# A change to a kernel

A Trainium2 kernel in Tile. Each change is traced through the code before it is run; then its result is given, and at the end why.

## The inputs

From the reference program:

~~~python
D_MODEL = 1024
BATCH = 1
SEQ = 1024
DEPTH = 1
DEC_BATCH = 8
DEC_SEQ = 4
PAST_LEN = 8192
PAGE_SIZE = 128
D_MIX = D_MODEL
HEAD_DIM = 64
A_HEADS = 6
B_HEADS = 6
C_HEADS = 4
A_WIDTH = A_HEADS * HEAD_DIM
B_WIDTH = B_HEADS * HEAD_DIM
C_WIDTH = C_HEADS * HEAD_DIM
A_DECAY_LORA = 32
A_AAA_LORA = 32
A_GATE_LORA = 64
A_COLS = 3 * A_WIDTH + A_DECAY_LORA + A_AAA_LORA + A_GATE_LORA
A_SPLITS = (A_WIDTH, 2 * A_WIDTH, 3 * A_WIDTH, 3 * A_WIDTH + A_DECAY_LORA, 3 * A_WIDTH + A_DECAY_LORA + A_AAA_LORA)
B_QKV = 3 * B_WIDTH
B_COLS = B_QKV + 2 * B_HEADS + B_WIDTH
C_COLS = 4 * C_WIDTH
IN_COLS = A_COLS + B_COLS + C_COLS
CONV_K = 4
CHUNK = 64
FF_HIDDEN = ((8 * D_MODEL // 3 + 255) // 256) * 256
N_ADA = 6
RMS_EPS = 1e-6
L2_EPS = 1e-6
GN_EPS = 64e-5
kernel_name = 'hybrid_rwkv7_gdn_hgrn2_adaln_step'
~~~

The reference program's inputs, by name, type and shape:

~~~text
x_prompt: float32 [1, 1024, 1024]
x_sample: float32 [8, 4, 1024]
c_prompt: float32 [1, 1024]
c_sample: float32 [8, 1024]
state_rwkv_shift: float32 [1, 8, 1024]
state_rwkv: float32 [1, 8, 6, 64, 64]
state_gdn_conv: float32 [1, 8, 3, 1152]
state_gdn: float32 [1, 8, 6, 64, 64]
state_hgrn: float32 [1, 8, 4, 64, 64]
w_ada: float32 [1, 1024, 6144]
b_ada: float32 [1, 6144]
norm_mix_w: float32 [1, 1024]
w_in: float32 [1, 1024, 3852]
rwkv_mu: float32 [1, 1280]
rwkv_w0: float32 [1, 384]
rwkv_w2: float32 [1, 32, 384]
rwkv_a0: float32 [1, 384]
rwkv_a2: float32 [1, 32, 384]
rwkv_g2: float32 [1, 64, 384]
rwkv_k_k: float32 [1, 384]
rwkv_k_a: float32 [1, 384]
rwkv_r_k: float32 [1, 6, 64]
rwkv_ln_w: float32 [1, 384]
rwkv_ln_b: float32 [1, 384]
gdn_conv_w: float32 [1, 4, 1152]
gdn_A_log: float32 [1, 6]
gdn_dt_bias: float32 [1, 6]
gdn_norm_w: float32 [1, 64]
hgrn_lb_logits: float32 [1, 256]
hgrn_norm_w: float32 [1, 64]
w_out: float32 [1, 1024, 1024]
norm_ffn_w: float32 [1, 1024]
w_ffn_in: float32 [1, 1024, 5632]
w_ffn_out: float32 [1, 2816, 1024]
final_norm_w: float32 [1024]
~~~

## The kernel

This version passes the check below. Parts that the changes do not touch are left out, as marked.

~~~python
import itertools
import contextlib
import heapq
import math
from contextlib import ExitStack
import numpy as np
import concourse.bass as bass
import concourse.tile as tile
from concourse import mybir
from concourse._compat import with_exitstack
F32 = mybir.dt.float32
F32R = mybir.dt.float32r
# ... lines 13 to 15 left out
PSUM = bass.MemoryType.PSUM
DRAM = bass.MemoryType.DRAM
P = 128
TP = 1024
NQ = 8
TQ = 4
TS = NQ * TQ
T = TP + TS
TH = T + NQ
CH = 64
NC = 17
TW = NC * CH
KT = 8
KH = 4
# ... lines 30 to 35 left out
SEGS = ((0, 6), (6, 12), (12, 17))
CHUNKS = ((0, 384), (384, 768), (768, 1056))
CHUNKS_A = ((0, 384), (384, 768), (768, 1064))
HW = 264
# ... lines 40 to 44 left out
NITS = 2
NIX = 2
NSL = 12
NKP = 24
NS3 = 3
NRAW = 10
LOW = 5000
HIGH = 1000
GATES = 3
# ... lines 54 to 66 stand in the diff
    n = 0
    def add(name, cnt=1):
        nonlocal n
        cols[name] = n
        n += cnt
    add("norm_mix", KT)
    add("norm_ffn", KT)
# ... lines 74 to 76 left out
    for g in range(3):
        for nm in ("mu_r", "mu_k", "mu_v", "w0", "a0", "k_k", "k_a", "r_k", "ln_w", "ln_b"):
# ... lines 79 to 117 left out
    same = ((s // TQ) == (t // TQ)) & (s < TS) & (t < TS)
# ... lines 119 to 144 left out
def fl(ap):
    return ap.rearrange("p a b -> p (a b)")
# ... lines 147 to 158 left out
        self.ops = []
# ... lines 160 to 169 left out
    def rearrange(self, *a, **k):
        return self._do("rearrange", *a, **k)
# ... lines 172 to 188 left out
class Op:
    __slots__ = ("i", "eng", "fn", "args", "kw", "pre", "succ", "npre", "hold", "lat", "ready", "prio", "cols", "wait", "dense", "new", "tiles",
# ... lines 191 to 196 left out
class Plan:
# ... lines 198 to 201 left out
        self.ops = []
# ... lines 203 to 206 left out
        self.off = 0
        self.masks = {}
        self.label = ""
        self.params = {}
    def tile(self, pool, shape, dt, tag, bufs=1, like=None):
# ... lines 212 to 232 left out
    def cover(self, v):
        ap = v.ap
        sp = self.space[v.t.tag]
        if sp == "ps":
            return 0, 128, 1
        if sp == "dr":
            p0, p1, off, dims = 0, 1, ap.offset, ap.ap
        else:
            ps = ap.ap[0][0]
            p0, off = divmod(ap.offset, ps)
# ... lines 243 to 259 left out
    def record(self, eng, fn, args, kw):
        o = Op()
        o.i = len(self.ops)
        o.eng, o.fn, o.args, o.kw = eng, fn, args, kw
        o.pre, o.succ, o.new, o.tiles = {}, [], [], []
        o.label = self.label
        o.prio = self.off
        o.after = o.next = None
        vs = [a for a in args if isinstance(a, View)] + [a for a in kw.values() if isinstance(a, View)]
        wr = []
        if isinstance(args[0], View):
            wr = [args[0]]
            vs = vs[1:]
# ... lines 273 to 282 left out
    def priority(self, n):
        self.off -= n
        yield
        self.off += n
    def glue(self, ops):
        a = ops[0]
        for o, n in zip(ops, ops[1:]):
            o.next = n
            for p, kind in n.pre.items():
                if p not in ops:
                    self.dep(a, p, kind)
            for t in n.tiles:
                if t not in a.tiles:
                    a.tiles.append(t)
                    t.ops.append(a)
    def after(self, p, o):
        self.dep(o, p, 1)
    def dep(self, o, p, kind):
        if p is not o and o.pre.get(p, 0) < kind:
            o.pre[p] = kind
    def touch(self, o, v, write):
        t = v.t
        if t.first is None:
            t.first = o
            o.new.append(t)
        if t not in o.tiles:
            o.tiles.append(t)
            t.left += 1
            t.ops.append(o)
# ... lines 312 to 320 left out
        if write:
# ... lines 322 to 327 left out
            t.writes.append((p0, p1, m, o))
        else:
            t.reads.append((p0, p1, m, o))
    def cost(self, o):
# ... lines 332 to 337 left out
        o.dense = False
        e = o.eng
        if e == "tensor":
            lhs, rhs = o.args[1], o.args[2]
            n = size(out)
            K = ap(lhs).shape[0]
# ... lines 344 to 353 stand in the diff
                o.hold = 2 * n / 2.4 + 2
                o.load = M / 2.4
            elif r:
                o.hold = max(M, n) / 2.4 + 3 if n >= 256 else max(M / 1.2, n / .6)
            elif K <= 32 and M <= 32:
# ... lines 359 to 364 stand in the diff
                o.hold = 2 * max(M, n) / 1.2 + 5
        elif e == "sync":
            o.hold = 675 if len(ap(out).shape) > 3 or (isinstance(o.args[1], View) and o.args[1].ap.ap[0][0] == 0) else 500
            n = size(out) * ap(out).shape[0] if self.in_sbuf(out) else size(o.args[1]) * ap(o.args[1]).shape[0]
            o.lat = 4 * n
        elif e == "scalar":
            if o.fn == "preload_act_table_set":
                o.hold = 1300
            else:
                n = size(out)
                o.hold = (51 if isp(o.args[1]) else 93) + n / 1.2
                if any(isinstance(o.kw.get(k), View) for k in ("scale", "bias")):
                    o.hold += 94
        elif e == "vector":
            n = size(out)
            c = sum(1 for a in list(o.args[1:]) + list(o.kw.values()) if isinstance(a, View) and size(a) == 1)
            if o.fn == "tensor_reduce":
                n = size(o.args[1])
            o.hold = 69 + n * 1.042 + 60 * c
            if o.fn in ("tensor_scalar", "tensor_copy", "memset") and not isp(o.args[1] if o.fn != "memset" else out):
                o.hold = 69 + n * .521 + 60 * c
        else:
            n = size(out)
            o.hold = {"tensor_tensor": 60 + 2.33 * n, "tensor_scalar": 100 + 3.5 * n, "tensor_copy": 120 + 3.3 * n,
                      "memset": 35 + .83 * n}[o.fn]
    def in_sbuf(self, v):
        return isinstance(v, View) and self.space[v.t.tag] != "dr"
    def order(self):
        ops = self.ops
        for o in ops:
            o.succ = []
            o.npre = len(o.pre)
            o.ready = 0
            for t in o.new:
                t.left, t.end, t.slot = len(t.ops), 0, None
        for o in ops:
# ... lines 401 to 407 stand in the diff
            for t in o.new:
                queue.setdefault(t.tag, []).append(t)
        given = {g for gs in self.gifts.values() for g in gs}
        free = {tag: [(0, s) for s in range(len(p)) if (tag, s) not in given] for tag, p in self.phys.items()}
        for f in free.values():
            heapq.heapify(f)
# ... lines 414 to 420 left out
        warm = {}
        warm2 = {}
        PH = int(self.params.get("ph", 4))
# ... lines 424 to 426 left out
        run, RUN = 0, int(self.params.get("run", 0))
        slack, slack2, slack3 = (self.params.get(x, d) for x, d in (("slack", 200), ("slack2", 400), ("slack3", 3000)))
        seq = []
        for o in ops:
            wait[o] = len(o.tiles)
# ... lines 432 to 434 left out
        def grant(tag):
            q, f = queue[tag], free[tag]
            while f and head[tag] < len(q):
# ... lines 438 to 441 left out
                for o in t.ops:
# ... lines 443 to 445 left out
        for o in ops:
            if o.npre == 0 and not o.tiles:
# ... lines 448 to 450 left out
        n = len(ops)
        while len(seq) < n:
            best = None
            for e in ENG:
                if avail[e] or e == "tensor" and full:
                    tm = clock[e]
                elif pend[e]:
# ... lines 458 to 465 left out
            while pend[e] and pend[e][0][0] <= tm:
                r, i, o = heapq.heappop(pend[e])
                heapq.heappush(full if e == "tensor" and o.dense else avail[e], (key(o), i, o))
            src = avail[e]
            if forced:
                key_ = (key(forced), forced.i, forced)
                src = avail[e] if key_ in avail[e] else full
# ... lines 473 to 475 left out
            elif e == "tensor" and full:
# ... lines 477 to 485 left out
                if not src or must or 0 < run < RUN or full[0] < src[0]:
                    src = full
# ... lines 488 to 490 left out
            _, _, o = heapq.heappop(src)
# ... lines 492 to 498 left out
            hold = o.hold
            if e == "tensor":
                k = int(tm // TICK)
                if warm.get(k - 1, 0) < WARM:
                    hold = hold * 2
# ... lines 504 to 554 left out
class Step:
    def __init__(self, ctx, tc):
        self.nc = Plan(tc, {"sb": ctx.enter_context(tc.tile_pool(name="sb", bufs=1)),
                            "ps": ctx.enter_context(tc.tile_pool(name="ps", bufs=1, space=PSUM)),
                            "dr": ctx.enter_context(tc.tile_pool(name="dr", bufs=1, space=DRAM))})
        self.msk = self.nc.tile("sb", [P, NRES], F32, "msk")
    def sl(self, dt=F32):
# ... lines 562 to 568 left out
    def raw(self, dt=F32):
        return self.nc.tile("sb", [P, 387], dt, "raw", NRAW, self.msk[:, 0:387])
    def act(self, dt=F32R):
        return self.nc.tile("sb", [P, TH], dt, "act", 16)
    def small(self, n, dt=F32, bufs=4, tag=None):
        return self.nc.tile("sb", [P, n], dt, tag or f"sm{n}", bufs)
    def tq(self):
        return self.nc.tile("sb", [P, NQ, CH], F32, "tq", 1)
    def psd(self):
        return self.nc.tile("ps", [P, 512], F32, "psd", 2)
    def psm(self):
        return self.nc.tile("ps", [P, 512], F32, "psm", 2)
    def psg(self):
        return self.nc.tile("ps", [P, 512], F32, "psg", 2)
    def psc(self):
        return self.nc.tile("ps", [P, 512], F32, "psc", 2)
    def load_consts(self, par, masks, lora):
# ... lines 586 to 593 left out
        x = self.raw()[:, 0:2 * P]
        nc.sync.dma_start(x, masks[:, NRES:NRES + 2 * P])
        nc.scalar.copy(self.blocks, x)
# ... lines 597 to 602 left out
    def p(self, name, n=1, off=0):
        c = PC[name] + off
        return self.par[:, c:c + n]
    def np(self, name):
        c = PC[name] - PC["mu_r0"]
        return self.npar[:, c:c + 1]
    def m(self, name):
# ... lines 610 to 617 stand in the diff
            self.tp = self.psg()
            for i, a in enumerate(arrs):
                self.nc.tensor.transpose(self.tp[0:w, P * i:P * i + P], a[:, c * CH:c * CH + w], self.m("ident"))
        o = CH * (c % 2)
        return self.tp[o:o + CH, 0:P * len(arrs)].rearrange("p (a h d) -> p a h d", h=2, d=CH)
    def headsum(self, x, n, which="bones", alloc=None):
        o = 0 if which == "bones" else P
        ps = (alloc or self.psm)()
        xs = [self.sl(F32R)[:, 0:n] for i in (0, 1)]
        self.split(*xs, x, self.nc.gpsimd)
        for i in (0, 1):
            self.nc.tensor.matmul(ps[:, 0:n], self.blocks[:, o:o + P], xs[i], start=i == 0, stop=i == 1)
# ... lines 630 to 647 left out
    def invert(self, tt, nc_):
# ... lines 649 to 663 left out
        nc.sync.dma_start(fl(x)[0:np_], self.masks[0:np_, o:o + 256])
        with nc.priority(SUBHI):
            for j in range(31):
# ... lines 667 to 669 left out
                xv = x[0:np_, 0:m, j:j + 1].broadcast_to([np_, m, ni])
                nc.vector.tensor_tensor(tq[0:np_, 0:m, 0:ni], nv, xv, op=ALU.mult)
# ... lines 672 to 675 left out
        tv = tb.rearrange("(h b c) m g i -> h b c (m g) i", h=2, b=2)
        ts = self.nc.tile("sb", [P, 6, 32], F32, "its", NITS)
# ... lines 678 to 706 left out
    def raw_a(self):
        rp = [self.raw() for _ in SEGS]
        self.nc.gpsimd.memset(rp[0][:, 0:1], 0.0)
        return rp
    def evac_a(self, rp):
        nc = self.nc
        def f(si, ps):
            r = rp[si]
            if si < 2:
                nc.scalar.copy(r[:, 1:385], ps[:, 0:384])
                nc.gpsimd.tensor_copy(rp[si + 1][:, 0:1], r[:, 384:385])
            else:
                nc.scalar.copy(r[:, 1:257], ps[:, 0:256])
                sv = r[:, 257:297].rearrange("p (q i) -> p q i", i=5)
                nc.scalar.copy(sv[:, :, 1:5], ps[:, 256:288].rearrange("p (q i) -> p q i", i=TQ))
                nc.scalar.copy(sv[:, :, 0:1], ps[:, 288:296].rearrange("p (q i) -> p q i", i=1))
        return f
# ... lines 724 to 756 left out
    def seg_a(self, g, si, rps, Ss, st0, outs):
# ... lines 758 to 764 left out
        nbt, kt, v, tt, bon, ka_, rt = (self.kp()[:, 0:n] for _ in range(7))
        dl = self.small(6, tag="dl", bufs=6)
# ... lines 767 to 769 left out
        self.sigmoid(sg, pw[:, 0:n], self.np(f"w0{g}"))
# ... lines 771 to 792 left out
        if si == 2:
            dls = self.small(NQ, tag="dls", bufs=2)
            nc.gpsimd.tensor_copy(dls, ep[:, n - CH + 3:n - CH + TS:TQ])
# ... lines 796 to 799 left out
        nc.vector.tensor_tensor(ka_, kk, ex, op=ALU.mult)
        ka = ex
        nc.gpsimd.tensor_tensor(ka, kk, aa, op=ALU.mult)
        nc.vector.scalar_tensor_tensor(nbt, ka, -1.0, em, op0=ALU.mult, op1=ALU.mult)
        pm = self.psm()
        for c in range(nch):
            sl = slice(c * CH, (c + 1) * CH)
            self.mm2(pm[:, sl], nbt[:, sl], ka_[:, sl], True, True)
# ... lines 808 to 816 left out
        nc.vector.tensor_tensor(kt, k, em, op=ALU.mult)
        nc.vector.tensor_tensor(rt, r, ep, op=ALU.mult)
# ... lines 819 to 821 left out
        yield
        next(inv, None)
        yield
        S = self.state0(Ss)
        yt = self.s3()[:, 0:n]
        for c in range(nch):
# ... lines 828 to 868 stand in the diff
                if c0 + c == 15:
                    nc.sync.dma_start(outs[0], S)
            else:
                self.sample_out(yo, red, 32)
            nc.scalar.copy(yt[:, sl], yo)
        pm = self.headsum(yt, n, "bmean", self.psg)
# ... lines 875 to 878 left out
        pv = self.headsum(sq, n, "bmean", self.psg)
# ... lines 880 to 882 left out
        pg = self.psg()
# ... lines 884 to 886 left out
        nc.sync.dma_start(outs[2][si], yc[:, 0:n1])
        Ss.append(S)
        yield
    def sample_state(self, xs, st0):
        nc = self.nc
        s0 = self.nc.tile("sb", [P, NQ, CH], F32, "s0", 1)
        nc.sync.dma_start(s0, st0)
        self.s0 = s0
        pq = self.psg()
        m = TS * len(xs)
# ... lines 897 to 904 stand in the diff
        rs = (slice(0, P),) if len(xs) == 2 else (slice(0, TS), slice(CH, CH + TS))
        for r in rs:
            nc.vector.tensor_tensor(tq[r], pq[r].rearrange("p (q d) -> p q d", d=CH), sel[r], op=ALU.mult)
            nc.vector.tensor_reduce(red[r], tq[r].rearrange("p q d -> p d q"), axis=mybir.AxisListType.X, op=ALU.add)
        return red
    def sample_out(self, yo, red, off):
        idt = self.m("ident")
        for h in (0, 1):
            r = slice(CH * h + off, CH * h + off + TS)
            self.nc.tensor.matmul(yo[CH * h:CH * h + CH, 0:TS], red[r], idt[r, r], start=False, stop=True)
    def sample_update(self, prods, dec, out, decay_all):
# ... lines 916 to 925 stand in the diff
        if decay_all:
            nc.vector.tensor_tensor(s0, s0, puv, op=ALU.add)
            nc.vector.tensor_tensor(s0, s0, d3, op=ALU.mult)
        else:
            nc.vector.tensor_tensor(s0, s0, d3, op=ALU.mult)
            nc.vector.tensor_tensor(s0, s0, puv, op=ALU.add)
        nc.sync.dma_start(out, s0)
    def raw_b(self, cst):
        rp = [self.raw() for _ in SEGS]
        self.nc.gpsimd.memset(rp[0][:, 0:3], 0.0)
        sv = rp[2][:, 259:315].rearrange("p (q i) -> p q i", i=7)
        self.nc.sync.dma_start(sv[:, :, 0:3], cst)
        return rp
    def evac_b(self, rp):
        nc = self.nc
        def f(si, ps):
            r = rp[si]
            if si < 2:
                nc.scalar.copy(r[:, 3:387], ps[:, 0:384])
                nc.gpsimd.tensor_copy(rp[si + 1][:, 0:3], r[:, 384:387])
            else:
                nc.scalar.copy(r[:, 3:259], ps[:, 0:256])
                sv = r[:, 259:315].rearrange("p (q i) -> p q i", i=7)
                nc.scalar.copy(sv[:, :, 3:7], ps[:, 256:288].rearrange("p (q i) -> p q i", i=TQ))
        return f
    def conv_out(self, rp, out):
        nc = self.nc
        cb = self.small(27, tag="cb", bufs=2)
        nc.gpsimd.tensor_copy(cb[:, 0:3], rp[2][:, 256:259])
        sv = rp[2][:, 259:315].rearrange("p (q i) -> p q i", i=7)
        nc.gpsimd.tensor_copy(cb[:, 3:27].rearrange("p (q i) -> p q i", i=3), sv[:, :, 4:7])
        nc.sync.dma_start(out, cb)
    def evac_gates(self, gd):
# ... lines 959 to 962 left out
        ar = slice(32, 38)
        nc.scalar.activation(nA[ar], self.p("A_log")[ar], AF.Exp)
        def f(si, ps):
# ... lines 966 to 969 left out
            nc.scalar.copy(p[0:CH, 0:w], ps[0:CH, 0:w])
            nc.scalar.copy(p2[0:CH, 0:w], ps[CH:P, 0:w])
# ... lines 972 to 993 left out
            if si == 2:
                gs = g[:, npr:npr + TS].rearrange("p (q i) -> p q i", i=TQ)
# ... lines 996 to 1016 left out
    def seg_b(self, g, si, rps, z, Ss, st0, outs):
# ... lines 1018 to 1025 left out
        bt, gs, es = (self.tok[:, i, g] for i in range(3))
# ... lines 1027 to 1034 left out
        for i, (nm, o3) in enumerate((("k", k), ("q", q), ("v", v))):
            rp = rps[(1, 0, 2)[i]]
            cv = self.sl()
            views = [(cv[:, 0:npr], lambda j: rp[:, j:j + npr])]
            if si == 2:
                sv = rp[:, 259:315].rearrange("p (q i) -> p q i", i=7)
                views.append((cv[:, npr:npr + TS].rearrange("p (q i) -> p q i", i=TQ), lambda j: sv[:, :, j:j + 4]))
                nc.gpsimd.memset(cv[:, npr + TS:n], 0.0)
            for o, src in views:
                nc.vector.tensor_scalar(o, src(0), self.p(f"cw_{nm}{g}", 1, 0), None, op0=ALU.mult)
                for j in (1, 2, 3):
                    nc.vector.scalar_tensor_tensor(o, src(j), self.p(f"cw_{nm}{g}", 1, j), o, op0=ALU.mult, op1=ALU.add)
# ... lines 1047 to 1050 left out
        nc.vector.tensor_tensor(t3(de), t3(gb), gs[:, c0:c1].unsqueeze(2).broadcast_to([P, nch, CH]), op=ALU.subtract)
# ... lines 1052 to 1058 left out
        if si == 2:
            dls = self.small(NQ, tag="dls", bufs=2)
            nc.gpsimd.tensor_copy(dls, eg[:, n - CH + 3:n - CH + TS:TQ])
# ... lines 1062 to 1069 left out
        for c in range(nch):
            sl = slice(c * CH, (c + 1) * CH)
            self.mm2(pm[:, sl], k[:, sl], nbk[:, sl], True, True)
# ... lines 1073 to 1080 left out
        pq = self.headsum(sq, n)
        self.rsqrt(sq, pq[:, 0:n], 0)
        nc.vector.scalar_tensor_tensor(q, q, 0.125, sq, op0=ALU.mult, op1=ALU.mult)
        pn = self.psm()
        for c in range(nch):
            sl = slice(c * CH, (c + 1) * CH)
            self.mm2(pn[:, sl], k[:, sl], q[:, sl], True, True)
# ... lines 1088 to 1090 left out
        yield
        next(inv, None)
        nc.gpsimd.tensor_tensor(ttv, ttv, bt[:, c0:c1].unsqueeze(2).broadcast_to([P, nch, CH]), op=ALU.mult)
        yield
        S = self.state0(Ss)
        yt = self.s3()[:, 0:n]
        for c in range(nch):
# ... lines 1098 to 1104 stand in the diff
            pc = self.psc()
            zp, up, sp, yo = (pc[:, CH * i:CH * i + CH] for i in range(4))
            zs = self.small(CH, tag="zs", bufs=2)
            if not smp:
                self.mm2(zp, kb[:, sl], S, True, True)
                nc.vector.tensor_tensor(zs, vs, zp, op=ALU.subtract)
            else:
                red = self.sample_state((kb[:, sl], qg[:, sl]), st0)
                nc.vector.tensor_tensor(zs, vs, red, op=ALU.subtract)
            self.mm2(up, ttv[:, c], zs, True, True)
            us = self.small(CH, tag="us", bufs=2)
            nc.scalar.copy(us, up)
            ue = self.small(CH, tag="sd", bufs=2)
            nc.gpsimd.tensor_tensor(ue, us, es[:, c0 + c:c0 + c + 1].broadcast_to([P, CH]), op=ALU.mult)
            if not smp:
                self.mm2(sp, ks, ue, True, True)
                Sn = self.small(CH, tag="S", bufs=3)
                nc.vector.scalar_tensor_tensor(Sn, S, dl[:, c:c + 1], sp, op0=ALU.mult, op1=ALU.add)
            else:
                self.sample_update(((ks, ue),), dls, outs[1], False)
            self.mm2(yo, us, qk[:, sl], True, False)
            if not smp:
                self.mm2(yo, S, qg[:, sl], False, True)
                S = Sn
                if c0 + c == 15:
                    nc.sync.dma_start(outs[0], S)
            else:
                self.sample_out(yo, red, 32)
            nc.scalar.copy(yt[:, sl], yo)
        self.rms_gate(yt, "gdn_nw", zg, si, outs[2])
        Ss.append(S)
        yield
    def rms_gate(self, y, nw, z, si, yd):
# ... lines 1138 to 1142 left out
        pm = self.headsum(sq, n, "bmean", self.psg)
# ... lines 1144 to 1148 left out
    def evac_plain(self, z, pad=None):
        nc = self.nc
        def f(si, ps):
            w = CHUNKS[si][1] - CHUNKS[si][0]
            nc.scalar.copy(z[si][:, 0:w], ps[:, 0:w])
# ... lines 1154 to 1176 left out
    def seg_c(self, j, si, q, pf, v, z, Ss, st0, outs):
# ... lines 1178 to 1203 left out
        if si == 2:
            dls = self.small(NQ, tag="dls", bufs=2)
            nc.gpsimd.tensor_copy(dls, e[:, n - CH + 3:n - CH + TS:TQ])
# ... lines 1207 to 1234 left out
        for li in range(1, 6):
# ... lines 1236 to 1239 left out
            xv = x.rearrange("p (m u) -> p m u", u=2 * hb)
            mid = bv[:, :, hb - 1:hb].broadcast_to([P, n // (2 * hb), hb])
            nc.gpsimd.tensor_tensor(xv[:, :, 0:hb], mid, bv[:, :, 0:hb], op=ALU.subtract)
            nc.gpsimd.tensor_tensor(xv[:, :, hb:], bv[:, :, hb:], mid, op=ALU.subtract)
# ... lines 1244 to 1248 left out
            nc.vector.tensor_tensor(xv[:, :, 0:hb], xv[:, :, 0:hb], kv[:, :, 0:hb], op=ALU.mult)
            nc.vector.tensor_tensor(xv[:, :, hb:], xv[:, :, hb:], qv[:, :, hb:], op=ALU.mult)
            for c in range(nch):
                sl = slice(c * CH, (c + 1) * CH)
                self.mm2(pa[:, sl], x[:, sl], x[:, sl], True, True)
            fill(A3, lambda v: self.lvm[:, v, li], t3(pa[:, 0:n]), li == 1, CH)
        yield
        yield
        S = self.state0(Ss)
        yt = self.s3()[:, 0:n]
# ... lines 1259 to 1265 stand in the diff
            pc = self.psc()
            sp, yo = (pc[:, CH * i:CH * i + CH] for i in range(2))
            if c0 + c < 16:
                self.mm2(sp, ks, vs, True, True)
                Sn = self.small(CH, tag="S", bufs=3)
                nc.vector.scalar_tensor_tensor(Sn, S, dl[:, c:c + 1], sp, op0=ALU.mult, op1=ALU.add)
                self.mm2(yo, S, qg[:, sl], True, False)
                self.mm2(yo, vs, A[:, sl], False, True)
                S = Sn
                if c0 + c == 15:
                    nc.sync.dma_start(outs[0], S)
            else:
                red = self.sample_state((qg[:, sl],), st0)
                self.sample_update(((ks, vs),), dls, outs[1], False)
                self.mm2(yo, vs, A[:, sl], True, False)
                self.sample_out(yo, red, 0)
            nc.scalar.copy(yt[:, sl], yo)
        self.rms_gate(yt, "hgrn_nw", zg, si, outs[2])
        Ss.append(S)
        yield
    def wtile(self, w, eng=None):
        n = w.shape[1]
        out = []
        for k0 in range(0, n, KH):
            m = min(KH, n - k0)
            x = self.wr()
# ... lines 1292 to 1297 stand in the diff
        return out
    def wtile_narrow(self, w):
        out = []
        for k0 in range(0, KT, KH):
            x = self.wr()
            self.nc.sync.dma_start(x, w[:, k0:k0 + KH])
            hi = self.nc.tile("sb", [P, KH, P], F32R, "wh", 4)
            self.nc.scalar.copy(hi, x)
            self.nc.gpsimd.tensor_tensor(hi[:, :, CH:P], x[:, :, CH:P], hi[:, :, CH:P], op=ALU.subtract)
            out += [hi[:, k] for k in range(KH)]
        return out
    def wr(self):
        return self.nc.tile("sb", [P, KH, P], F32, "wr", 4)
    def dmm(self, o, terms, first=True, last=True):
        n = len(terms)
        for i, ((wh, wl), (xh, xl)) in enumerate(terms):
# ... lines 1314 to 1325 stand in the diff
        for ci, (a, b) in enumerate(chunks):
            if banks:
                ps = pss[ci]
            else:
                ps = self.psd()
                with self.nc.priority(-LOW):
                    self.dmm(ps[:, 0:b - a], [term(k, a, b) for k in range(KT)])
            evac(ci, ps)
    def load_levels(self, lvm):
        nc = self.nc
        for v in (0, 1):
            x = fl(self.wr())[:, 0:7 * CH]
            nc.sync.dma_start(x, lvm[:, 7 * CH * v:7 * CH * v + 7 * CH])
            nc.vector.tensor_copy(self.lvm[:, v].rearrange("p b c -> p (b c)"), x)
    def silu_c(self, cT):
        nc = self.nc
        self.ct = self.nc.tile("sb", [P, KT, 32], F32, "ct")
        x = self.raw()[:, 0:KT * 32].rearrange("p (k n) -> p k n", n=32)
        nc.sync.dma_start(x, cT)
# ... lines 1345 to 1363 stand in the diff
        a = self.sl()[:, 0:256]
        nc.scalar.copy(a, ps[:, 0:256])
        po = bank()
        for i, t in enumerate(tiles):
            nc.tensor.transpose(po[:, P * i:P * i + P], a[:, P * i:P * i + P], self.m("ident"))
        for i, t in enumerate(tiles):
            nc.vector.tensor_reduce(self.mod[:, t, :], po[:, P * i:P * i + P].rearrange("p (g n) -> p n g", n=32)[:, 0:9],
                                    axis=mybir.AxisListType.X, op=ALU.add)
            nc.vector.tensor_scalar(self.mod[:, t, :], self.mod[:, t, :], self.p("b_ada", 1, t),
                                    1.0 if t // KT in (1, 4) else 0.0, op0=ALU.add, op1=ALU.add)
    def rstd(self, xs, w, direct=0, bank=None, out=None, eng=None):
        nc = self.nc
        acc = self.s3()[:, 0:w]
        ps = (bank or self.psm)()[:, 0:w]
        for k in range(KT):
            sq = self.sl()[:, 0:w] if k else acc
            nc.scalar.activation(sq, xs[k][:, 0:w], AF.Square)
# ... lines 1381 to 1397 left out
    def final(self, x1, si, o_y):
# ... lines 1399 to 1401 left out
        xs = [x1[k][si][:, 0:n] for k in range(KT)]
        r, acc = self.s3()[:, 0:n], self.s3()[:, 0:n]
        ps = self.bank()[:, 0:n]
        direct = FDIR[si]
        for k in range(KT):
            sq = self.sl()[:, 0:n] if k else acc
            last = nc.scalar.activation(sq, xs[k], AF.Square)
# ... lines 1409 to 1413 left out
        if si == 0:
            self.rsqrt(r, r, 0, nc.scalar.copy(r, ps))
# ... lines 1416 to 1418 left out
        for k in range(KT):
            w = self.p("norm_fin", 1, k)
            if FIN[si][k] == "p":
                nc.scalar.activation(xs[k], xs[k], AF.Copy, scale=w)
                nc.gpsimd.tensor_tensor(xs[k], xs[k], r, op=ALU.mult)
            else:
                nc.vector.scalar_tensor_tensor(xs[k], xs[k], w, r, op0=ALU.mult, op1=ALU.mult)
# ... lines 1426 to 1431 left out
    def split(self, hi, lo, x, eng=None):
        self.nc.scalar.copy(hi, x)
        (eng or self.nc.vector).tensor_tensor(lo, x, hi, op=ALU.subtract)
    def rstd_half(self, x1, h):
        nc = self.nc
        ps = self.bank()[:, 0:HW]
# ... lines 1438 to 1454 left out
    def ffn_input(self, x1, rs, sc, g):
# ... lines 1456 to 1459 left out
        def h(k, hf, i):
# ... lines 1461 to 1470 left out
            if n < HW:
                tv = t[:, n:HW].rearrange("p (q i) -> p q i", i=TQ)
# ... lines 1473 to 1506 left out
    def ffn_up(self, w, x):
# ... lines 1508 to 1513 left out
        def ws(t):
            hi = nc.tile("sb", [P, KH, P], F32R, "wh", 4)
# ... lines 1516 to 1536 left out
        nc.scalar.copy(p1, prod(w1, x[0]))
# ... lines 1538 to 1552 left out
        for a, b in ((ga, c21), (gb, u3)):
            nc.vector.tensor_tensor(a, a, b, op=ALU.mult)
            gh, gl = self.raw(F32R), self.raw(F32R)
            self.split(gh[:, 0:HW], gl[:, 0:HW], a)
            out.append((gh, gl))
        return out
    def gated_half(self, xs, ps, gate, h):
        nc = self.nc
        for si, o, d, n in self.half(h):
            x = xs[si][:, o:o + n]
            nc.vector.scalar_tensor_tensor(x, ps[:, d:d + n], gate[:, 0:1], x, op0=ALU.mult, op1=ALU.add)
        if h == 3:
            self.gated_seq(xs[2], ps, HW - TS, gate)
    def gated_seq(self, x, ps, d, gate):
        nc = self.nc
        w = CHUNKS[2][1] - CHUNKS[2][0]
        t = self.small(TS, tag="ga", bufs=2)
# ... lines 1570 to 1580 left out
def kernel_body(ctx, tc, xT, hpT, cT, w_ada, par, masks, lvm, lora, w_in, w_out, w_fi, w_fo,
                            st_a, st_b, st_c, st_conv,
                            o_y, o_h, o_ap, o_as, o_bp, o_bs, o_cp, o_cs, o_conv):
    st = Step(ctx, tc)
    nc = st.nc
    nseg = len(SEGS)
    wid = [b - a for a, b in CHUNKS]
    xs = [[st.kp() for _ in SEGS] for k in range(KT)]
    def load_x(si):
        for k in range(KT):
            nc.sync.dma_start(xs[k][si][:, 0:wid[si]], xT[:, k, CHUNKS[si][0]:CHUNKS[si][1]])
    st.table("natural_log_exp_and_others")
    st.silu_c(cT)
# ... lines 1594 to 1599 stand in the diff
    sc1 = st.nc.tile("sb", [P, KT, 9], F32, "sc1")
# ... lines 1601 to 1607 stand in the diff
                load_x(2)
            R = [st.rstd([xs[j][si] for j in range(KT)], wid[si], bank=st.psc) for si in range(nseg)]
            w01.append(st.wtile(w_in[1]))
        nc.vector.tensor_scalar(sc1[:, k], st.mod[:, KT + k], st.p("norm_mix", 1, k), None, op0=ALU.mult)
        hi, lo = st.act(), st.act()
        for si, (a, b) in enumerate(CHUNKS):
            x = xs[k][si]
            st.modulate(x, x, R[si], sc1[:, k], st.mod[:, k], si)
            nc.scalar.copy(hi[:, a:b], x[:, 0:b - a])
            nc.vector.tensor_tensor(lo[:, a:b], x[:, 0:b - a], hi[:, a:b], op=ALU.subtract)
        nc.gpsimd.tensor_copy(hl[:, k, 0:1], xs[k][2][:, 255:256])
        nc.gpsimd.tensor_copy(hl[:, k, 1:9], xs[k][2][:, 259:288:TQ])
        nc.scalar.copy(hi[:, T:TH], hp[:, k])
        nc.vector.tensor_tensor(lo[:, T:TH], hp[:, k], hi[:, T:TH], op=ALU.subtract)
        hs.append((hi, lo))
    nc.sync.dma_start(o_h, hl)
    st.load_levels(lvm)
    st.lower_bound()
    yd = [nc.tile("dr", [P, T], F32, f"yd{k}") for k in range(KT)]
    ydc = [[yd[k][:, a:b] for a, b in CHUNKS] for k in range(KT)]
# ... lines 1628 to 1634 stand in the diff
        with nc.priority(-LOW):
            wt = st.wtile_narrow(w_in[10])
        for si, (a, b) in enumerate(CHUNKS):
            ps = st.psd()
            with nc.priority(-LOW):
                for k in range(KT):
                    for i in (0, 1):
                        nc.tensor.matmul(ps[:, 0:b - a], wt[k], hs[k][i][:, a:b], start=k + i == 0, stop=k + i == KT)
            ev(si, ps)
    def pair_a(g):
        rps = []
        def job(i):
            rp = st.raw_a()
            st.dense(w_in[1 + 3 * g + i], hs, CHUNKS_A, st.evac_a(rp), *(((st.psg, st.psc, st.psc), w01[1]) if g + i == 0 else ()))
            rps.append(rp)
        return ([lambda i=i: job(i) for i in range(3)],
                lambda: st.mixer_a(g, rps, st_a[:, g], (o_ap[:, g], o_as[:, g], ydc[g])))
    def pair_b(g):
        rps, z = [], []
        def job(i):
            rp = st.raw_b(st_conv[:, 3 * g + i])
            st.dense(w_in[11 + 4 * g + i], hs, CHUNKS, st.evac_b(rp))
            st.conv_out(rp, o_conv[:, 3 * g + i])
            rps.append(rp)
        def jobz():
            z.extend(st.raw() for _ in SEGS)
            st.dense(w_in[14 + 4 * g], hs, CHUNKS, st.evac_plain(z))
        return ([lambda i=i: job(i) for i in range(3)] + [jobz],
                lambda: st.mixer_b(g, rps, z, st_b[:, g], (o_bp[:, g], o_bs[:, g], ydc[3 + g])))
    def pair_c(j):
        t = {}
        def job(i):
            x = [st.raw() for _ in SEGS]
            t["fqvz"[i]] = x
            w = w_in[23 + 4 * j + (1, 0, 2, 3)[i]]
            ev = st.evac_plain(x, 0.0 if i in (1, 2) else None)
            st.dense(w, hs, CHUNKS, ev, (st.psd, st.psd, st.psm) if (i, j) == (3, 1) else None)
        return ([lambda i=i: job(i) for i in range(4)],
                lambda: st.mixer_c(j, t["q"], t["f"], t["v"], t["z"], st_c[:, j], (o_cp[:, j], o_cs[:, j], ydc[6 + j])))
    def ada_job(b):
        j = KT + 2 * (b - KT)
        st.ada(w_ada[b], (j + KT, j + KT + 1))
# ... lines 1677 to 1680 left out
    for n, (jobs, mixer) in zip(ADAS, pairs):
        for i in range(n):
            jobs.append(lambda b=b + i: ada_job(b))
# ... lines 1684 to 1690 left out
    for pi, (jobs, mixer) in enumerate(pairs):
# ... lines 1692 to 1707 left out
    rs, st.turn = [], 0
# ... lines 1709 to 1720 left out
        ps = st.bank()
# ... lines 1722 to 1725 left out
    PV = (nc.vector, nc.gpsimd)
    ya, yb = load_y(0), load_y(2)
    for m in range(KT):
        wt = st.wtile(w_out[m][:, 0:KT - 1], PV)
# ... lines 1730 to 1732 left out
    wt = st.wtile(w_out[:, :, KT - 1].rearrange("m p n -> p m n"))
# ... lines 1734 to 1740 left out
    for m in range(KT):
        with nc.priority(PB):
            wt = st.wtile(w_out[m], PV)
# ... lines 1744 to 1746 left out
    for g in (0, 1):
# ... lines 1748 to 1767 left out
        gs = []
# ... lines 1769 to 1778 left out
    for _ in itertools.chain(*fin):
# ... lines 1780 to 1785 left out
def pack_inputs(inp):
# ... lines 1787 to 1796 left out
    tiles = [(k, KT + k) for k in range(KT)] + [(2 * KT + 2 * i, 2 * KT + 2 * i + 1) for i in range(16)]
    wt = np.stack([wa[:, :, :, list(t)] for t in tiles])
# ... lines 1799 to 1855 left out
def unpack_outputs(o):
# ... lines 1857 to 1861 left out
    def ss(a, n, tr):
# ... lines 1863 to 1872 left out
def kernel(**inputs):
# ... lines 1874 to 1878 left out
    for name in _ORDER:
        a = packed[name]
        arrays[f"in_{name}_dram"] = a
        args.append(nc.dram_tensor(f"in_{name}_dram", a.shape, mybir.dt.from_np(a.dtype), kind="ExternalInput").ap())
    for name, shape in _OUT.items():
        args.append(nc.dram_tensor(f"out_{name}_dram", shape, F32, kind="ExternalOutput").ap())
# ... lines 1885 to 1888 left out
~~~

## The check

Each version is built for the chip and then run in the instruction-level simulator with its race detector on. The run must end, and the outputs must be finite and agree with the reference within bounds. A version can fail by a data race, a semaphore race, a deadlock, NaN or inf, wrong values, a read of memory that it has not written, or a refusal by the build. The simulator fills memory that was never written with NaN and refuses most reads of bytes that still belong to an earlier tile. Tile gives a tile its slot at its first write; tiles of one tag take their slots in the order in which the code first writes them, while other ready work may be reordered; a deadlock over slots is found when the kernel is built.

## Change 1, to the kernel above

~~~diff
--- before.py
+++ after.py
@@ -54,13 +54,18 @@
 ADAS = (0, 4, 4, 4, 4, 0, 0, 0)
 PB = 600
 LATEX = 100
+USE = "ss"
+RAWS = 4
+RAWQ = 0
+WUP = 30
 FDIR = (0, 0, 2)
 FIN = ("vvvvvvvv", "vpvpvpvp", "vvpvvpvp")
 XR = "pppppppp"
 TSE = "ssssssss"
 TAD = "vvppvvpp"
 LOE = "vvvvvvvvvvvvvv"
-ENGW = "pvpvpvpvpvp"
+ENGW = "ppvpvpvpvvv"
+HS = (slice(0, 64), slice(64, 128))
 LEVELS = (1, 2, 4, 8, 16, 32)
 def param_columns():
     cols = {}
@@ -344,10 +349,11 @@
             M = size(lhs)
             r = ap(rhs).dtype == F32R
             o.cols = n * (1 if r or o.fn == "transpose" else 2) * K / 128
-            o.dense = r and n >= 256
+            o.dense = r and n >= 256 and self.off < 9000
             o.wait = M * .83 - 40
             if o.kw.get("tile_position", (0, 0))[1]:
                 o.cols = 0
+            q0 = ap(out).offset // ap(out).ap[0][0]
             p0 = self.cover(rhs)[0] if isinstance(rhs, View) else 0
             o.load = M / 1.2
             if o.fn == "transpose":
@@ -359,6 +365,8 @@
                 o.hold = 56 if p0 == 32 else 27
             elif K <= 64 and M <= 64:
                 o.hold = 27 if p0 >= 64 else 2 * max(M, n) / 1.2 + 3
+            elif M == 64 and not r and o.fn == "matmul":
+                o.hold = 27 if q0 >= 64 else 2 * max(M, n) / 1.2 + 3
             elif M <= 32:
                 o.hold = 27 if o.kw["tile_position"][1] else n * 4 / 2.4 + 2
             else:
@@ -401,7 +409,7 @@
             for p, kind in o.pre.items():
                 p.succ.append((o, kind))
         key = self.params.get("key") or (lambda o: o.i + o.prio)
-        margin = self.params.get("margin", 20)
+        margin = self.params.get("margin", 10)
         late = self.params.get("late", 0)
         queue = {}
         for o in ops:
@@ -610,8 +618,9 @@
         o, w = MASK_COLS[name]
         return self.msk[:, o:o + w]
     def mm2(self, out, lhsT, rhs, start, stop):
-        hs = (slice(0, CH), slice(CH, P))
-        self.nc.glue([self.nc.tensor.matmul(out[r], lhsT[r], rhs[r], start=start, stop=stop) for r in hs])
+        self.nc.glue([self.nc.tensor.matmul(out[r], lhsT[r], rhs[r], start=start, stop=stop) for r in HS])
+    def mmx(self, out, lhsT, rhs, start, stop):
+        self.nc.glue([self.nc.tensor.matmul(out[h], lhsT[h], rhs[h], start=start, stop=stop) for h in (0, 1)])
     def tokens(self, arrs, c, nch):
         if c % 2 == 0:
             w = CH * min(2, nch - c)
@@ -828,41 +837,50 @@
             smp = c0 + c == 16
             sl = slice(c * CH, (c + 1) * CH)
             gp = self.psg()
-            self.mm2(gp[:, 0:64], kt[:, sl], ka_[:, sl], True, True)
-            self.mm2(gp[:, 64:128], kt[:, sl], rt[:, sl], True, True)
-            self.mm2(gp[:, 128:192], nbt[:, sl], rt[:, sl], True, True)
+            g3 = [gp[:, CH + CH * h:2 * CH + CH * h] for h in (0, 1)]
+            k_, a_, r_, b_ = ([x[r, sl] for r in HS] for x in (kt, ka_, rt, nbt))
+            self.mmx([gp[r, 0:CH] for r in HS[::-1]], k_, a_, True, True)
+            self.mmx([g3[h][HS[1 - h]] for h in (0, 1)], k_, r_, True, True)
+            self.mmx([g3[h][HS[h]] for h in (0, 1)], b_, r_, True, True)
             gs = self.small(192, tag="gs", bufs=3)
             nc.vector.tensor_tensor(gs, gp[:, 0:192], self.m("m3s" if smp else "m3"), op=ALU.mult)
+            g3 = [gs[:, CH + CH * h:2 * CH + CH * h] for h in (0, 1)]
             tp = self.tokens((nbt, kt, v), c, nch)
-            ts = self.small(192, tag="ts", bufs=3)
+            ts = self.small(256, tag="ts", bufs=3)
+            tv = ts.rearrange("p (a h d) -> p a h d", h=2, d=CH)
             for h in (0, 1):
-                nc.scalar.copy(ts[CH * h:CH * h + CH].rearrange("p (a d) -> p a d", d=CH), tp[:, :, h])
-            nbs, kts, vs = (ts[:, CH * i:CH * i + CH] for i in range(3))
+                nc.scalar.copy(tv[HS[1 - h], :, h], tp[:, 1:3, h])
+                nc.scalar.copy(tv[HS[h], 0, h], tp[:, 0, h])
+            nk, uv = ([tv[:, i, h] for h in (0, 1)] for i in (0, 1))
+            v_ = [uv[h][HS[1 - h]] for h in (0, 1)]
+            g1 = [gs[r, 0:CH] for r in HS[::-1]]
             pc = self.psc()
             zp, up, sp, yo = (pc[:, CH * i:CH * i + CH] for i in range(4))
             zs = self.small(CH, tag="zs", bufs=2)
+            z_, s_, y_ = ([x[r] for r in HS] for x in (zp, sp, yo))
             if not smp:
-                self.mm2(zp, gs[:, 0:CH], vs, True, False)
+                self.mmx(z_, g1, v_, True, False)
                 self.mm2(zp, ka_[:, sl], S, False, True)
                 nc.scalar.copy(zs, zp)
             else:
                 red = self.sample_state((ka_[:, sl], rt[:, sl]), st0)
-                self.mm2(zp, gs[:, 0:CH], vs, True, True)
+                self.mmx(z_, g1, v_, True, True)
                 nc.vector.tensor_tensor(zs, red, zp, op=ALU.add)
             self.mm2(up, ttv[:, c], zs, True, True)
-            us = self.small(CH, tag="us", bufs=2)
-            nc.scalar.copy(us, up)
+            for h in (0, 1):
+                if USE[h] == "s":
+                    nc.scalar.copy(uv[h][HS[h]], up[HS[h]])
+                else:
+                    nc.vector.tensor_copy(uv[h][HS[h]], up[HS[h]])
             if not smp:
                 sd = self.small(CH, tag="sd", bufs=2)
                 nc.vector.tensor_scalar(sd, S, dl[:, c:c + 1], None, op0=ALU.mult)
-                self.mm2(sp, nbs, us, True, False)
-                self.mm2(sp, kts, vs, False, True)
+                self.mmx(s_, nk, uv, True, True)
                 Sn = self.small(CH, tag="S", bufs=3)
                 nc.vector.scalar_tensor_tensor(Sn, sp, dl[:, c:c + 1], sd, op0=ALU.mult, op1=ALU.add)
             else:
-                self.sample_update(((kts, vs), (nbs, us)), dls, outs[1], True)
-            self.mm2(yo, us, gs[:, 128:192], True, False)
-            self.mm2(yo, vs, gs[:, CH:128], False, False)
+                self.sample_update(list(zip(nk, uv)), dls, outs[1], True)
+            self.mmx(y_, uv, g3, True, False)
             if not smp:
                 self.mm2(yo, S, rt[:, sl], False, True)
                 S = Sn
@@ -897,8 +915,7 @@
         kx = self.small(CH, tag="kx", bufs=2)
         for i, x in enumerate(xs):
             nc.gpsimd.tensor_copy(kx[:, TS * i:TS * i + TS], x[:, 0:TS])
-        hs = (slice(0, CH), slice(CH, P))
-        nc.glue([nc.tensor.matmul(pq[r.start:r.start + m, :], kx[r, 0:m], fl(s0[r]), start=True, stop=True) for r in hs])
+        nc.glue([nc.tensor.matmul(pq[r.start:r.start + m, :], kx[r, 0:m], fl(s0[r]), start=True, stop=True) for r in HS])
         tq = self.tq()
         sel = self.m("sel2").unsqueeze(2).broadcast_to([P, NQ, CH])
         red = self.small(CH, tag="red", bufs=2)
@@ -916,10 +933,13 @@
         nc = self.nc
         pu = self.psg()
         sel = self.m("sel1").unsqueeze(2).broadcast_to([P, NQ, CH])
-        for i, (ks, u) in enumerate(prods):
+        for h, (ks, u) in enumerate(prods):
             ux = self.tq()
             nc.vector.tensor_tensor(ux, u.unsqueeze(1).broadcast_to([P, NQ, CH]), sel, op=ALU.mult)
-            self.mm2(pu, ks, fl(ux), i == 0, i == len(prods) - 1)
+            if len(prods) == 1:
+                self.mm2(pu, ks, fl(ux), True, True)
+            else:
+                nc.tensor.matmul(pu[HS[h]], ks, fl(ux), start=True, stop=True)
         s0 = self.s0
         d3 = dec.unsqueeze(2).broadcast_to([P, NQ, CH])
         puv = pu.rearrange("p (q d) -> p q d", d=CH)
@@ -1098,7 +1118,7 @@
             smp = c0 + c == 16
             sl = slice(c * CH, (c + 1) * CH)
             tp = self.tokens((k, v), c, nch)
-            ts = self.small(192, tag="ts", bufs=3)
+            ts = self.small(256, tag="ts", bufs=3)
             for h in (0, 1):
                 nc.scalar.copy(ts[CH * h:CH * h + CH, 0:128].rearrange("p (a d) -> p a d", d=CH), tp[:, :, h])
             ks, vs = ts[:, 0:CH], ts[:, CH:2 * CH]
@@ -1259,7 +1279,7 @@
         for c in range(nch):
             sl = slice(c * CH, (c + 1) * CH)
             tp = self.tokens((kh, v), c, nch)
-            ts = self.small(192, tag="ts", bufs=3)
+            ts = self.small(256, tag="ts", bufs=3)
             for h in (0, 1):
                 nc.scalar.copy(ts[CH * h:CH * h + CH, 0:128].rearrange("p (a d) -> p a d", d=CH), tp[:, :, h])
             ks, vs = ts[:, 0:CH], ts[:, CH:2 * CH]
@@ -1292,6 +1312,8 @@
             self.nc.sync.dma_start(x[:, 0:m], w[:, k0:k0 + m])
             hi = self.nc.tile("sb", [P, KH, P], F32R, "wh", 4)
             lo = self.nc.tile("sb", [P, KH, P], F32R, "wl", 4)
+            if k0 == 0:
+                self.wh0 = hi
             self.nc.scalar.copy(hi[:, 0:m], x[:, 0:m])
             (eng[k0 // KH] if eng else self.nc.gpsimd).tensor_tensor(lo[:, 0:m], x[:, 0:m], hi[:, 0:m], op=ALU.subtract)
             out += [(hi[:, k], lo[:, k]) for k in range(m)]
@@ -1314,12 +1336,16 @@
             self.nc.tensor.matmul(o, wh, xh, start=first and i == 0, stop=False)
             self.nc.tensor.matmul(o, wh, xl, start=False, stop=False)
             self.nc.tensor.matmul(o, wl, xh, start=False, stop=last and i == n - 1)
-    def dense(self, w, xs, chunks, evac, banks=None, wt=None):
+    def dense(self, w, xs, chunks, evac, banks=None, wt=None, warm=0):
+        nc = self.nc
         with self.nc.priority(-LOW):
             wt = wt or self.wtile(w)
             term = lambda k, a, b: (wt[k], (xs[k][0][:, a:b], xs[k][1][:, a:b]))
             if banks:
                 pss = [bk() for bk in banks]
+                with nc.priority(-LOW):
+                    for _ in range(warm):
+                        nc.tensor.matmul(pss[-1][:, 0:2 * P], wt[0][0], fl(self.w0)[:, 0:2 * P], start=True, stop=True)
                 for k in range(KT):
                     for (a, b), ps in zip(chunks, pss):
                         self.dmm(ps[:, 0:b - a], [term(k, a, b)], k == 0, k == KT - 1)
@@ -1345,19 +1371,27 @@
         self.sigmoid(self.ct, x)
         nc.vector.tensor_tensor(self.ct, self.ct, x, op=ALU.mult)
         self.mod = self.nc.tile("sb", [P, 48, 9], F32, "mod")
-    def ada(self, w, tiles, early=False):
+    def ada(self, w, tiles, early=None):
         nc = self.nc
         bank = self.psm
         ps = bank()
         ops = []
-        if early:
+        if early == "int":
             e = fl(nc.tile("sb", [P, 32, 32], F32, "int", NINT))
         for qt in range(4):
-            xv = (e[:, 256 * (qt - 1):256 * (qt - 1) + 512] if early and qt % 2 else fl(self.wr())).rearrange("p (k n) -> p k n", n=256)
-            nc.sync.dma_start(xv, w[qt // 2][:, 2 * (qt % 2):2 * (qt % 2) + 2])
+            src = w[qt // 2][:, 2 * (qt % 2):2 * (qt % 2) + 2]
+            if early == "raw" and (qt % 2 or RAWS > 4):
+                xv = [self.raw()[:, 0:256] for i in (0, 1)]
+                for i in (0, 1):
+                    (nc.sync, nc.scalar)[RAWQ * i].dma_start(xv[i], src[:, i])
+            else:
+                xv = e[:, 256 * (qt - 1):256 * (qt - 1) + 512] if early == "int" and qt % 2 else fl(self.wr())
+                xv = xv.rearrange("p (k n) -> p k n", n=256)
+                nc.sync.dma_start(xv, src)
+                xv = [xv[:, i, :] for i in (0, 1)]
             for i in (0, 1):
                 k = 2 * (qt % 2) + i
-                ops.append(nc.tensor.matmul(ps[32 * k:32 * k + 32, 0:256], self.ct[:, 2 * qt + i, :], xv[:, i, :],
+                ops.append(nc.tensor.matmul(ps[32 * k:32 * k + 32, 0:256], self.ct[:, 2 * qt + i, :], xv[i],
                                             start=qt < 2, stop=qt >= 2, tile_position=(0, 32 * k)))
             if qt % 2:
                 nc.glue(ops[-4:])
@@ -1594,6 +1628,7 @@
     load_x(0)
     st.load_consts(par, masks, lora)
     w01 = [st.wtile(w_in[0])]
+    st.w0 = st.wh0
     hp = st.nc.tile("sb", [P, KT, NQ], F32, "hp")
     nc.sync.dma_start(hp, hpT)
     hl = st.nc.tile("sb", [P, KT, 9], F32, "hl")
@@ -1601,7 +1636,7 @@
     hs = []
     R = []
     for k in range(KT):
-        st.ada(w_ada[k], (k, KT + k), True)
+        st.ada(w_ada[k], (k, KT + k), ("int", "raw")[k % 2])
         if k == 0:
             load_x(1)
             with nc.priority(-LATEX):
@@ -1628,7 +1663,7 @@
     gd = [nc.tile("dr", [2, 6, (c1 - c0) * CH], F32, f"gd{c0}") for c0, c1 in SEGS]
     def lora_job():
         rp = st.raw_a()
-        st.dense(w_in[0], hs, CHUNKS_A, st.evac_a(rp), (st.psd, st.psd, st.psg), w01[0])
+        st.dense(w_in[0], hs, CHUNKS_A, st.evac_a(rp), (st.psd, st.psd, st.psg), w01[0], WUP)
         st.lora_prep(rp)
     def gates_job():
         ev = st.evac_gates(gd)
~~~

### Trace

1. Hunks, in order.
- Constants: USE="ss", RAWS=4, RAWQ=0, WUP=30, HS, a new ENGW string.
- `cost`, `margin`: planner timing only.
- `mm2` uses HS; new `mmx` takes per-head lists.
- `seg_a` loop: crossed layouts in `gp` (psg), `gs`, `ts` (now 256 wide); `us` is folded into `ts`; `sp` and `yo` get K=128 matmuls (psc).
- `sample_state`: HS. `sample_update`: per-head K=128 matmul into `pu` (psg).
- `seg_b`, `seg_c`: `ts` 256 wide.
- `wtile` saves `wh0`; `dense` adds warm-up matmuls into `pss[-1]`, reading `self.w0` (tag wh).
- `ada`: raw tiles for odd k. `tile_hybrid_step_kernel`: `st.w0`, mode per k, WUP.

2. Layout of `gp`. `k_[h]` lies on partitions HS[h], so h=0 runs on PE rows 0-63 and h=1 on rows 64-127.
- mmx 1: h=0 writes partitions 64-127, columns 0:64; h=1 writes partitions 0-63, columns 0:64.
- mmx 2: h=0 writes 64-127, columns 64:128; h=1 writes 0-63, columns 128:192.
- mmx 3: h=0 writes 0-63, columns 64:128; h=1 writes 64-127, columns 128:192.
All six blocks of [128,192] are written once before `nc.vector.tensor_tensor(gs, gp[:, 0:192], ...)`. Each has start and stop set, so clearing bits loses no partial sum.

3. Do two row tiles now write one bank and quadrant? Before the change `mm2` kept rows 0-63 on output partitions 0-63 and rows 64-127 on 64-127, so a quadrant of `gp` saw one row tile only. Now quadrants 2-3 of the `gp` bank are written by row tile 0 (mmx 1 and 2, h=0) and by row tile 64 (mmx 3, h=1). Quadrants 0-1 are written by row tile 64 (mmx 1 and 2, h=1) and by row tile 0 (mmx 3, h=0). In issue order:
- mmx 2 h=0: tile (0,64)
- mmx 2 h=1: tile (64,0)
- mmx 3 h=0: tile (0,0)
- mmx 3 h=1: tile (64,64)
The second and third are neighbours: different row tiles, both 64x64, the same bank, partitions 0-63, 64 fp32 columns each.

4. What orders them? The Trainium skill, PSUM — Partial Sum Buffer, states that different row tiles cannot access one bank at the same time, that software must synchronise them, and that two such writes in one tiling mode into one bank and quadrant raised the collision error from 4 columns up. The Trainium skill, TensorE: Matmul & The Clock Gate, states that matmuls start and end in program order, but that those on distinct row groups run concurrently, a few ns apart. Order alone therefore does not separate them. Tile gives two TensorE instructions queue order only. `glue` joins the two matmuls within one `mmx` and adds no wait between mmx 2 and mmx 3. The regions are disjoint columns (128:192 and 64:128), and all inputs `kt, rt, nbt` are ready beforehand, so no data wait falls between them. The planner may slot other matmuls in between, but no printed line forces that. This is a PSUM bank conflict, reached in the first chunk of the first `seg_a`.

5. The same pattern in `pc`. `self.mmx(z_, g1, v_, True, False)`: `g1[0]=gs[64:128,0:64]` and `v_[0]=uv[0][HS[1]]` run on rows 64-127 into `zp[0:64]`; h=1 runs on rows 0-63 into `zp[64:128]`. Next comes `self.mm2(zp, ka_[:, sl], S, False, True)`, whose first half runs on rows 0-63 into `zp[0:64]`. So `zp[0:64]` is accumulated from row tile 64 and then row tile 0, on the same addresses. The second matmul needs `S`, which can already be there: at c=0 it comes from `state0`. A second unseparated pair results. The Trainium skill does not say how a K=128 matmul beside a 64-row tile behaves (`mmx(y_, ...)` followed by `mm2(yo, S, ...)`).

6. Values. `tv` is [P,2,2,64] = 256 columns; `tp` has a = (nbt, kt, v).
- `tv[HS[1-h], :, h] <- tp[:, 1:3, h]` puts kt in a=0 and v in a=1.
- `tv[HS[h], 0, h]` receives nbt.
- `uv[h][HS[h]]` receives `up[HS[h]]`.
So `nk[h]` is nbs on HS[h] and kts on the other half, and `uv[h]` is us on HS[h] and vs on the other half. `mmx(s_, nk, uv)` gives nbs·us + kts·vs, the old sum. `g3[h]` holds b·r on HS[h] (pairs with us) and k·r on the other half (pairs with vs), which matches the old `yo`. All eight blocks of `ts` are written before their reads.

7. Mask `m3`. Old columns 64:128 and 128:192 masked k·r and b·r; both blocks now hold a mix of the two. This is right only if those two mask blocks are equal and equal across partition halves. The lines that build the masks are left out.

8. Accumulation bits in `pc`. The `zp` group closes before `up` starts. `sp` is a single start/stop matmul. `yo` starts in `mmx(y_, ..., True, False)`, then `mm2` or `sample_out` adds. Can `sp`'s start fall inside the `yo` group and clear its bits? Both now become ready on `uv`. How `touch` orders them is left out, but `cover` returns `0, 128, 1` for any PSUM view, so the planner treats the whole tile as one region and writes follow code order. No fault is shown here.

9. `sample_update`. For h=0 and 1, `ux` is `uv[h]` times `sel1` over 128 partitions, and `pu[HS[h]]` = `nk[h]`ᵀ·`fl(ux)` is [64,512], one bank. Tag tq has one slot: the h=0 `ux` is freed by its matmul before h=1 writes. The single-product callers keep `mm2`.

10. Warm-up. `st.w0` is the first wh tile of `w_in[0]`, written in full by `scalar.copy(hi[:, 0:m], ...)` with m=4. It is the tile behind `wt[0][0]`, which `lora_job` already holds, so no slot lives longer. Both operands are F32R and the output is 256 columns of psg. The later `dmm` opens with `start=first and i == 0` and overwrites columns 0:296, so the warm-up values are gone before `evac`.

11. `ada` with "raw". For qt=1 and 3, two raw tiles each, four in all out of NRAW=10; qt=0 and 2 use `wr`. Each 256-column slice is filled by a `sync` DMA (`RAWQ * i` = 0) before its matmul. The glue over four matmuls holds one wr tile and two raw tiles at once. The raw tiles taken earlier in `silu_c` and `load_consts` are freed after their reads, so the slots suffice.

12. Space. `ts` grows by 64×4×3 = 768 bytes per partition. The `us` tag remains for `seg_b`. The total cannot be formed from the printed lines. The user of ENGW is left out.

13. Weighing. Values, coverage and slots close, apart from the unprinted masks. The fault that follows from printed lines is the loss of the row-tile to quadrant pairing in `gp` and `zp`: writes from two row tiles reach one bank and quadrant with only queue order between them, in every chunk of `seg_a`. It ranks above a mask mismatch or a space refusal, which are merely possible. The forecast is a PSUM bank conflict.

Verdict before the run: it fails with a data race (chance of passing: 35 in 100).

### Result

The version failed with a data race.

~~~text
PsumBankConflict: PSUM bank conflict (core 0): PE WRITE(psg_0_152) and the earlier PE WRITE(psg_0_152) both use PSUM bank 6, partitions 0-31, and nothing orders them: the earlier instruction is PE instruction #379 and engine PE is only synchronized with PE instructions through #333. PSUM collision: two Tensor Engine matmuls from different row tiles (stationary operands at SBUF partitions 64 and 0, tiling mode 64x64) write the same PSUM bank quadrant (partitions 0-63 and 0-63) without ordering. The PE array runs different row tiles of one tiling mode concurrently; on trn2 this is NRT error 1004 (PSUM_COLLISION) at 4 or more fp32 columns per matmul and silently wrong sums at 1-2 columns.
Prior Instruction I-1959 :  PE Matmult out=[dt.float32@psg_0_152_set+128:[[512, 64], [1, 64]]] in=[dt.float32@kp_17_81_set+24576:[[384, 64], [1, 64]], dt.float32@kp_16_80_set+24576:[[384, 64], [1, 64]]] start_tensor_calc=True stop_tensor_calc=True tile_size=(64, 64) tile_position=(64, 0) 
Current Instruction I-1963 :  PE Matmult out=[dt.float32@psg_0_152_set+64:[[512, 64], [1, 64]]] in=[dt.float32@kp_17_81_set:[[384, 64], [1, 64]], dt.float32@kp_1_65_set:[[384, 64], [1, 64]]] start_tensor_calc=True stop_tensor_calc=True tile_size=(64, 64) tile_position=(0, 0) 
~~~

## Trying a fix

Steps 3 and 4 found it: I-1959 is mmx 2, h=1, tile (64,0), columns from 128 of psg_0_152; I-1963 is mmx 3, h=0, tile (0,0), columns from 64. Step 5's zp pair repeats it. Both pairs need another engine's read between them.

~~~diff
--- before.py
+++ after.py
@@ -842,7 +842,9 @@
             self.mmx([gp[r, 0:CH] for r in HS[::-1]], k_, a_, True, True)
             self.mmx([g3[h][HS[1 - h]] for h in (0, 1)], k_, r_, True, True)
+            gs = self.small(192, tag="gs", bufs=3)
+            m3 = self.m("m3s" if smp else "m3")
+            nc.vector.tensor_tensor(gs[:, 0:CH], gp[:, 0:CH], m3[:, 0:CH], op=ALU.mult)
             self.mmx([g3[h][HS[h]] for h in (0, 1)], b_, r_, True, True)
-            gs = self.small(192, tag="gs", bufs=3)
-            nc.vector.tensor_tensor(gs, gp[:, 0:192], self.m("m3s" if smp else "m3"), op=ALU.mult)
+            nc.vector.tensor_tensor(gs[:, CH:192], gp[:, CH:192], m3[:, CH:192], op=ALU.mult)
             g3 = [gs[:, CH + CH * h:2 * CH + CH * h] for h in (0, 1)]
             tp = self.tokens((nbt, kt, v), c, nch)
@@ -860,7 +862,8 @@
             z_, s_, y_ = ([x[r] for r in HS] for x in (zp, sp, yo))
             if not smp:
-                self.mmx(z_, g1, v_, True, False)
-                self.mm2(zp, ka_[:, sl], S, False, True)
+                self.mmx(z_, g1, v_, True, True)
                 nc.scalar.copy(zs, zp)
+                self.mm2(zp, ka_[:, sl], S, True, True)
+                nc.vector.tensor_tensor(zs, zs, zp, op=ALU.add)
             else:
                 red = self.sample_state((ka_[:, sl], rt[:, sl]), st0)
~~~

Bank tracking makes the vector read of `gp` wait for mmx 2 and mmx 3 wait for that read; the scalar copy separates the `zp` pair likewise. No tile is added. The `yo` pair mixes 128-row and 64-row modes, outside the message's "one tiling mode"; `sample_out` mixed modes before and passed. The unprinted `m3` blocks remain a risk. Passing is more likely than not. Chance of passing: 75 in 100.

The patched version passed the check.

The run confirms that the patched version passes the simulator's check, values included; it was not run on a chip. The patch cures the fault and keeps the crossed layout. It gives up the single mask multiply, the issue of mmx 3 behind mmx 2 with no wait on another engine, and the accumulation of `zp` in PSUM. "Both pairs need another engine's read" is too strong, since separate banks would also serve. The `zp` hunk was not tested alone.

## Why change 1 failed

The rule is in the message and in the PSUM page that step 4 names: matmuls from different row tiles of one tiling mode may not write one bank and quadrant at the same time, and software has to order them. Before the change `mm2` protected these lines: `out[r]`, `lhsT[r]` and `rhs[r]` share one slice, so one row tile wrote each quadrant. On a chip the two writes collide where they overlap in time.

The trace in hindsight. Steps 3 and 4 decided it. Step 13's "in every chunk of `seg_a`" holds for `gp` alone: the `zp` pair arises only under `if not smp`, since in the sample chunk no second matmul adds to `zp`.

The first run stopped before the `zp` pair of step 5. The patched version separates that pair too, so no run shows it failing by itself.

The pass settles what steps 7, 8 and 12 left open on left-out lines: the mask blocks serve the crossed layout within the check's bounds, the accumulation in `pc` holds, and the wider `ts` fits. It also bears out the values of steps 6 and 9, and the warm-up and raw-tile code of steps 10 and 11, which the patched version keeps. The pair that step 5 left open, `mmx(y_, ...)` followed by `mm2(yo, S, ...)`, stands unchanged in the patched version and raised no report.

To carry over. When a change sends a row-tiled matmul to output partitions other than those of its operands, list the (row, column) tile of every matmul into that PSUM tile. If two row tiles of one tiling mode reach the same quadrant of one bank, a real wait, an explicit drain or separate banks must lie between them, because disjoint columns and queue order do not protect them.
